# Transformer layer: two attentions, layer norms, 32 routed experts with overflow

A Trainium2 kernel in Tile, and a series of changes to it. Each change is traced through the code, then its result is given.

The kernel takes 256 tokens of 1024 features through input projections, two kinds of attention, output projections and a first layer norm, then through a top-4 routing over 32 experts and a second layer norm. Routing becomes one-hot matrices of capacity 64, with which the tensor engine gathers token columns from `h_perm`; tokens beyond the capacity are handled by a `tc.If` and `tc.For_i` block at `e == OVER`. The expert loop runs `up_proj`, `swiglu` and `down` for each expert, except that the last expert's down projection follows the loop in `half_down`; `combine` and, for the last two experts, `pair_combine` add the weighted results into four PSUM tiles `acc[t][k]` that stay open from `e == 2` until after the loop. The sync queue streams expert weights ahead into right-side SBUF pools, while the scalar and vector engines share the work of emptying PSUM. Tile orders the engines by tracked accesses and hands each tag's slots on as earlier tiles are released.

## The inputs

The reference program's inputs, by name, type and shape:

~~~text
x: float32 [1, 256, 1024]
w_in: float32 [1, 1024, 4360]
b_forget: float32 [1, 8]
sink: float32 [1, 2, 4]
w_proj_swa: float32 [1, 512, 1024]
w_proj_fox: float32 [1, 512, 1024]
w_out: float32 [1, 1024, 1024]
ln1_g: float32 [1, 1024]
ln1_b: float32 [1, 1024]
w_router: float32 [1, 1024, 32]
b_router: float32 [1, 32]
w_gate_up: float32 [1, 32, 1024, 2048]
b_gate_up: float32 [1, 32, 2048]
w_down: float32 [1, 32, 1024, 1024]
b_down: float32 [1, 32, 1024]
ln2_g: float32 [1, 1024]
ln2_b: float32 [1, 1024]
~~~

## The kernel

This version passes the check below. Parts that the changes do not touch are left out, as marked.

~~~python
import math
from contextlib import ExitStack
import numpy as np
import concourse.bass as bass
import concourse.tile as tile
from concourse import mybir
from concourse.bass import ds
F32 = mybir.dt.float32
F32R = mybir.dt.float32r
I32 = mybir.dt.int32
AF = mybir.ActivationFunctionType
OP = mybir.AluOpType
AX = mybir.AxisListType
ET = mybir.EngineType
PSUM = bass.MemoryType.PSUM
P = 128
D = 1024
T = 256
NE = 32
CAP = 64
NEXTRA = T // CAP - 1
NSLOT = 16
OVER = 12
REST = 10
SMALL = 20
EPS = 1e-5
ALPHA = 2.0 ** 0.25
BIG = 1.0e30
QA, KA, VA, QF, KF, VF, FL, GA, GF, WIN = 0, 512, 640, 768, 1280, 1792, 2304, 2312, 3336, 4360
def layer(tc, x, w_in, b_forget, sink, w_proj_swa, w_proj_fox, w_out, ln1_g, ln1_b, w_router, b_router,
          w_gate_up, b_gate_up, w_down, b_down, ln2_g, ln2_b, out):
    nc = tc.nc
    x, w_in, out = x[0], w_in[0], out[0]
    w_gate_up, w_down = w_gate_up[0], w_down[0]
    pe, act, dve, pool, sp = nc.tensor, nc.scalar, nc.vector, nc.gpsimd, nc.sync
    def row_bcast(ap, n):
        return bass.AP(tensor=ap.tensor, offset=ap.offset, ap=[[0, P], [1, n]])
    with ExitStack() as ctx:
        per = ctx.enter_context(tc.tile_pool(name="per", bufs=1))
        slot_of = [4, 5, 1, 0, 7, 8, 2, 3, 9, 6]
        small = ExitStack()
        slots = {i: small.enter_context(tc.tile_pool(name=f"slot{i}", bufs=1, side="right")) for i in reversed(slot_of)}
        ctx.enter_context(tc.manual_schedule())
        def slot_tile(i, dt=F32):
            return slots[i].tile([P, 4096], dt, name="w", tag="w")
        h_perm = per.tile([P, 2, 8, P], F32, name="h_perm")
        ident = per.tile([P, P], F32, name="ident")
        bT = per.tile([P, 8, 2, NE], F32, name="bT")
        iota_s = per.tile([P, CAP], F32, name="iota_s")
        posm = per.tile([P, 2, NE], F32, name="posm")
        gate = per.tile([P, 2, NE], F32, name="gate")
        novf = per.tile([1, 1], I32, name="novf")
        oexp = per.tile([1, NSLOT], I32, name="oexp")
        ooff = per.tile([P, NSLOT], F32, name="ooff")
        cnt = per.tile([P, NE], F32, name="cnt")
        ones = per.tile([P, P], F32, name="ones")
        eps = per.tile([P, 1], F32, name="eps")
        gcol = per.tile([P, 2, 8], F32, name="gcol")
        warm = per.tile([P, 1], F32, name="warm")
        tri = per.tile([P, P], F32, name="tri")
        alpha_i = per.tile([P, P], F32, name="alpha_i")
        gb = per.tile([P, 2, D], F32, name="gb")
        top = per.tile([P, 2, 8], F32, name="top")
        mask = per.tile([P, 2, NE], F32, name="mask")
        sel = per.tile([P, 2, 4, NE], F32, name="sel")
        def carve(tl, state, shape):
            n = int(np.prod(shape))
            v = tl[:, state[0]:state[0] + n]
            state[0] += n
            assert state[0] <= 4096
            names = "abcd"[:len(shape)]
            if len(shape) > 1:
                v = v.rearrange("p (" + " ".join(names) + ") -> p " + " ".join(names),
                                **{k: s for k, s in zip(names, shape)})
            return v
        flip = [0]
        def evac(dst, src, scale=None):
            flip[0] ^= 1
            if flip[0]:
                act.activation(dst, src, AF.Copy, scale=1.0 if scale is None else scale)
            elif scale is None:
                dve.tensor_copy(dst, src)
            else:
                dve.tensor_scalar(dst, src, scale, None, op0=OP.mult)
        def table(func):
            act.activation(warm, eps, func)
        def split(hi, lo, src):
            act.activation(hi, src, AF.Copy)
            dve.tensor_tensor(lo, src, hi.bitcast(F32), op=OP.subtract)
        items = [("G", 0, q) for q in range(4)]
        for e in range(1, NE):
            items += [("G", e, q) for q in range(4)] + [("D", e - 1, q) for q in range(2)]
        items += [("D", NE - 1, q) for q in range(2)]
        where, nxt, big = {}, [0], []
        def fetch(kind, e, q, r, n=1):
            src, m = (w_gate_up, 2) if kind == "G" else (w_down, 4)
            src = src[e].rearrange("a (p c) n -> p (a c) n", c=8)[:, m * q:m * q + m * n, :]
            sp.dma_start(r.rearrange("p (c n) -> p c n", c=m * n), src)
        def fetch_last(k, r):
            src = w_down[NE - 1].rearrange("(p c) n -> p c n", c=8)[:, :, 512 * k:512 * k + 512]
            dst = r.rearrange("p (c n) -> p c n", c=8)
            cuts = (0, 2, 4, 6, 7, 8) if k else (0, 4, 6, 7, 8)
            for c0, c1 in zip(cuts, cuts[1:]):
                sp.dma_start(dst[:, c0:c1], src[:, c0:c1])
        def big_tile():
            return big[nxt[0] // 2 % 5].tile([P, 2 * 4096], F32, name="ww", tag="ww")
        def load_next(n=1):
            while n > 0 and nxt[0] < len(items):
                i = nxt[0]
                kind, e, q = items[i]
                if i < SMALL:
                    where[kind, e, q] = slot_tile(slot_of[i % 10])
                    fetch(kind, slice(e, e + 1), q, where[kind, e, q])
                    m = 1
                else:
                    if not big:
                        small.close()
                        for u in reversed(range(5)):
                            big.append(ctx.enter_context(tc.tile_pool(name=f"two{u}", bufs=1, side="right")))
                        big.reverse()
                    r = big_tile()
                    for a in range(2):
                        where[kind, e, q + a] = r[:, 4096 * a:4096 * a + 4096]
                    if i + 2 < len(items):
                        fetch(kind, slice(e, e + 1), q, r, 2)
                    else:
                        for k in range(2):
                            fetch_last(k, where[kind, e, k])
                    m = 2
                nxt[0] += m
                n -= m
# ... lines 132 to 146 left out
        with tc.tile_pool(name="hd", bufs=1) as hd:
            x_sb = hd.tile([P, 2, D], F32, name="x_sb")
            for t in range(2):
                sp.dma_start(x_sb[:, t], x[t * P:(t + 1) * P])
            wr = hd.tile([P, 8, NE], F32, name="wr")
            brt = hd.tile([P, NE], F32, name="brt")
            lnr = hd.tile([16, P], F32, name="lnr")
            SUBS = [[(KA, 128)], [(VA, 128), (FL, 8)], [(QA, 128), (QA + 256, 128)], [(QA + 128, 128), (QA + 384, 128)]]
# ... lines 155 to 157 left out
            def load_in(i):
                r = waits[i % 3 if i < 12 else i % 2]
                n = sum(m for _, m in SUBS[i])
                raws[i] = []
                o = 0
                for n0, m in SUBS[i]:
                    dst = r[:, 8 * o:8 * (o + m)].rearrange("p (c n) -> p c n", n=m)
                    sp.dma_start(dst, w_in_v[:, :, n0:n0 + m])
                    raws[i].append(dst)
                    o += m
            p2_ctx = ExitStack()
            with ExitStack() as at_ctx:
                at_pool = ExitStack()
                at = at_pool.enter_context(tc.tile_pool(name="at", bufs=1))
                pjp = at_ctx.enter_context(tc.tile_pool(name="pj", bufs=2, space=PSUM))
                scp = at_ctx.enter_context(tc.tile_pool(name="sc", bufs=3, space=PSUM))
                tpp = at_ctx.enter_context(tc.tile_pool(name="tp", bufs=3, space=PSUM))
                for i in range(3):
                    load_in(i)
                jp = kf[:, 0, :P].bitcast(I32)
                pool.iota(jp, pattern=[[1, P]], base=0, channel_multiplier=-1)
                dve.tensor_scalar(ident, jp, 0.0, None, op0=OP.is_equal)
                dve.tensor_scalar(alpha_i, ident, ALPHA, None, op0=OP.mult)
                pool.iota(iota_s, pattern=[[1, CAP]], base=1, channel_multiplier=0,
                          allow_small_or_imprecise_dtypes=True)
                dve.memset(eps, EPS)
                pool.memset(ones, 1.0)
                bfb = at.tile([P, 8], F32, name="bfb")
                sp.dma_start(bfb, row_bcast(b_forget, 8))
                snk = at.tile([P, 8], F32, name="snk")
                sp.dma_start(snk, row_bcast(sink, 8))
                dve.tensor_scalar(tri, jp, 0.0, None, op0=OP.is_ge)
                neg1 = at.tile([P, P], F32R, name="neg1")
                act.activation(neg1, ones, AF.Copy, scale=-1.0)
                odd = at.tile([P, 2], F32, name="odd")
                bgu = s8[:2 * NE, 0:1024]
                for k in range(2):
                    sp.dma_start(bgu[NE * k:NE * k + NE], b_gate_up[0][:, 1024 * k:1024 * k + 1024])
                v = at.tile([P, 2, 640], F32, name="v")
                cau = at.tile([P, 2, P], F32, name="cau")
                swa = at.tile([P, 3, P], F32, name="swa")
                dve.tensor_scalar(cau[:, 1], jp, 0.0, -BIG, op0=OP.is_gt, op1=OP.mult)
                dve.tensor_scalar(swa[:, 1], jp, 0.0, BIG, op0=OP.is_le, op1=OP.mult)
                tmp = cau[:, 0]
                dve.tensor_scalar(tmp, jp, -1.0, None, op0=OP.mult)
                for b in (0, 2):
                    dve.tensor_sub(swa[:, b], tmp, cau[:, 1])
                dve.scalar_tensor_tensor(swa[:, 1], tmp, float(P), swa[:, 1], op0=OP.add, op1=OP.add)
                dve.memset(cau[:, 0], 0.0)
                dve.tensor_reduce(odd[:, 0:1], ident[:, 1::2], axis=AX.X, op=OP.add)
                dve.tensor_reduce(odd[:, 1:2], ident[:, 0::2], axis=AX.X, op=OP.add)
                LF = at.tile([P, 2, 2, P], F32, name="S", bufs=2)
                pool.memset(LF, 0.0)
                x_v = x_sb.rearrange("p t (i c) -> p t c i", c=8)
                def turn_x(t, c0):
                    pt = (tpp if t else pjp).tile([P, 4, P], F32, name="tp" if t else "pj")
                    for c in range(4):
                        pe.transpose(pt[:, c, :], x_v[:, t, c0 + c, :], ident)
                    cs = slice(c0, c0 + 4)
                    split(xh[:, cs, t * P:(t + 1) * P], xl[:, cs, t * P:(t + 1) * P], pt)
# ... lines 218 to 238 left out
                def projT(i, dst, scale=None):
                    hi, lo = hls[i]
                    n = hi.shape[2] // P
                    pt = pjp.tile([P, 2, T], F32, name="pj")
                    for j in range(n):
                        cs = slice(j * P, (j + 1) * P)
                        for c in range(8):
                            pe.matmul(pt[:, j, :], hi[:, c, cs], xh[:, c, :], start=c == 0, stop=False)
                            pe.matmul(pt[:, j, :], hi[:, c, cs], xl[:, c, :], start=False, stop=False)
                            pe.matmul(pt[:, j, :], lo[:, c, cs], xh[:, c, :], start=False, stop=c == 7)
                    evac(dst, pt if n > 1 else pt[:, 0], scale)
                def projN(i, dst):
                    hi, lo = hls[i]
                    n = hi.shape[2]
                    pt = pjp.tile([P, 2, 256], F32, name="pj")
# ... lines 254 to 261 left out
                fl = at.tile([P, 2, 8], F32, name="fl")
# ... lines 263 to 273 left out
                lf = at.tile([P, 2, 8], F32, name="lf")
                z, az, e1, u1, ln_u, d1, m1 = [at.tile([P, 2, 8], F32, name=f"lf{i}") for i in range(7)]
# ... lines 276 to 291 left out
                cum = at.tile([P, 2, 384], F32R, name="cum")
                cq = at.tile([P, 2, 8], F32, name="cq")
                def cums():
                    pt = tpp.tile([P, 2, T], F32, name="tp")
# ... lines 296 to 299 left out
                    hi = at.tile([P, 2, T], F32R, name="S", bufs=2)
                    act.activation(hi, pt, AF.Copy)
                    even = hi.bitcast(F32)
                    lo = at.tile([P, 2, T], F32, name="PT")
# ... lines 304 to 308 left out
                    pq = tpp.tile([P, 2, 8], F32, name="tp")
# ... lines 310 to 317 left out
                nsnk = at.tile([P, 8], F32, name="nsnk")
                dve.tensor_scalar(nsnk, snk, -1.0, None, op0=OP.mult)
                st, PTs = {}, {}
                PTb.append(at.tile([P, 2, 384], F32, name="PT"))
                def scores(i):
# ... lines 323 to 325 left out
                    sc = [scp.tile([P, 384], F32, name="sc") for _ in range(2)]
# ... lines 327 to 336 left out
                    S = at.tile([P, 2, 384], F32, name="S", bufs=2)
                    mx = at.tile([P, 2, 2], F32, name="mx", bufs=2)
                    sm = at.tile([P, 2, 2], F32, name="sm", bufs=2)
# ... lines 340 to 359 left out
                    if not fox:
                        es = at.tile([P, 2, 2], F32, name="es", bufs=2)
# ... lines 362 to 370 left out
                def transposes(i):
                    S, PT = st[i], PTb[i % 2]
                    for s in range(2):
                        pt = tpp.tile([P, 384], F32, name="tp")
                        for b in range(3):
                            pe.transpose(pt[:, b * P:(b + 1) * P], S[:, s, b * P:(b + 1) * P], ident)
                        act.activation(PT[:, s], pt, AF.Copy)
                    PTs[i] = PT
                def pv(i):
                    fox, j = divmod(i, 4)
                    PT = PTs[i]
                    yt = tpp.tile([P, T], F32, name="tp")
                    for b, (o0, o1, c0) in enumerate(((0, 256, 0), (128, 256, 256))):
                        for s in range(2):
                            vc = 128 + 64 * (2 * j + s) if fox else 64 * s
                            pe.matmul(yt[64 * s:64 * s + 64, o0:o1], v[:, b, vc:vc + 64],
                                      PT[:, s, c0:c0 + o1 - o0], start=b == 0, stop=b == 1)
                    split(yh[:, fox, j], yl[:, fox, j], yt)
                hl, more2 = {}, []
                def split_u(u):
# ... lines 391 to 394 left out
                    if 4 < u < 9:
                        w_r = more[:, 1024 * (u - 5):1024 * (u - 4)].rearrange("p (k n) -> p k n", k=2)
                    elif u > 23 and u % 2 == 0:
                        if u == 24:
                            more2.append(slot_tile(9, F32R))
                        w_r = more2[0][:, 512 * (u - 24):512 * (u - 22)].rearrange("p (k n) -> p k n", k=2)
                    else:
                        w_r = p2.tile([P, 2, 512], F32R, name="w_r", bufs=5)
# ... lines 403 to 406 left out
                for i in range(10):
# ... lines 408 to 419 left out
                    if i == 0:
                        pt = tpp.tile([P, 8, 2 * NE], F32, name="tp")
                        for c in range(8):
                            pe.transpose(pt[:, c, :], bgu.rearrange("e (p c) -> e c p", c=8)[:, c, :],
                                         ident[:2 * NE, :2 * NE])
                        act.activation(bT.rearrange("p c k e -> p c (k e)"), pt, AF.Copy)
                        cums()
                        sp.dma_start(wr, w_router[0].rearrange("(c p) e -> p c e", c=8))
                        for k, g in enumerate((ln1_g, ln1_b)):
                            sp.dma_start(lnr[8 * k:8 * k + 8], g[0].rearrange("(c p) -> c p", c=8))
                            sp.dma_start(gcol[:, k], g[0].rearrange("(p c) -> p c", c=8))
                        sp.dma_start(brt, row_bcast(b_router, NE))
                        sp.dma_start(gb[:, 0], row_bcast(ln1_g, D))
                        sp.dma_start(gb[:, 1], row_bcast(ln1_b, D))
                        load_next(2)
                    if i == 7:
                        wpa, wpf = [slot_tile(n).rearrange("p (u n) -> p u n", n=D) for n in (1, 0)]
                        wps = w_proj_swa[0].rearrange("(k j p) n -> k p j n", k=2, p=64)
                        for k in range(2):
                            sp.dma_start(wpa[64 * k:64 * k + 64], wps[k])
                        sp.dma_start(wpf, w_proj_fox[0].rearrange("(j p) n -> p j n", p=P))
                    if i > 7:
                        if i == 8:
                            wo = [slot_tile(2 + k).rearrange("p (u n) -> p u n", n=D) for k in range(2)]
                        sp.dma_start(wo[i - 8], w_out[0].rearrange("(k c p) n -> k p c n", p=P, k=2)[i - 8])
                    if i == 8:
                        at_pool.close()
                        p2 = p2_ctx.enter_context(tc.tile_pool(name="p2", bufs=1))
# ... lines 448 to 455 left out
            xp = ctx.enter_context(tc.tile_pool(name="xp", bufs=2, space=PSUM))
            gp = ctx.enter_context(tc.tile_pool(name="gp", bufs=2, space=PSUM))
            accp = ctx.enter_context(tc.tile_pool(name="acc", bufs=1, space=PSUM))
            def acc_tiles():
                return [[accp.tile([P, 512], F32, name=f"acc{t}{k}") for k in range(2)] for t in range(2)]
            wb = hd.tile([P, 8, NE], F32, name="wb")
            gnat = hd.tile([P, 2, 8], F32, name="gnat")
            sums = hd.tile([P, 2, NE], F32, name="sums")
            lower = acc_tiles()
            banks = {(0, n0): lower[n0 // 2][n0 % 2] for n0 in range(4)}
            for i in range(2):
                banks[1, i] = gp.tile([P, 512], F32, name="G")
                banks[1, 2 + i] = xp.tile([P, 512], F32, name="X")
            def mix_lo(n0):
                ns = slice(2 * n0, 2 * n0 + 2)
                dve.tensor_tensor(xl[:, ns], raw_f[:, ns], xh[:, ns].bitcast(F32), op=OP.subtract)
# ... lines 472 to 498 left out
            mv = hd.tile([P, 2, 2], F32, name="mv")
            stt = [hd.tile([P, 2, 6], F32, name=f"stt{t}") for t in range(2)]
            rs = hd.tile([P, 2], F32, name="rs")
            nm = hd.tile([P, 2], F32, name="nm")
            OH0 = hd.tile([P, 2, 2, CAP], F32, name="OH0")
            tix = hd.tile([P, 2, 8], mybir.dt.uint32, name="tix")
            iota_e = hd.tile([P, NE], F32, name="iota_e")
            lgN = hd.tile([P, 2, NE], F32, name="lgN")
            shf = hd.tile([P, 2, NE], F32, name="shf")
            pool.iota(iota_e, pattern=[[1, NE]], base=0, channel_multiplier=0, allow_small_or_imprecise_dtypes=True)
            def out_proj(c, t, k):
                ts = slice(t * P, (t + 1) * P)
                hi, lo = hl[16 + 2 * c + k]
                for a, w in ((xh, hi), (xh, lo), (xl, hi)):
                    pe.matmul(po[t][k], a[:, c, ts], w, start=c == 0 and a is xh and w is hi, stop=c == 7 and a is xl)
            def residual(t, k):
                ks = slice(512 * k, 512 * k + 512)
                dve.scalar_tensor_tensor(r[:, t, ks], r[:, t, ks], ALPHA, po[t][k], op0=OP.mult, op1=OP.add)
                dve.bn_stats(stt[t][:, k], r[:, t, ks])
                if k:
                    dve.bn_aggr(mv[:, t], stt[t])
                    act.activation(rs[:, t:t + 1], mv[:, t, 1:2], AF.Sqrt, bias=eps)
            def shift(t):
                dve.reciprocal(rs[:, t:t + 1], rs[:, t:t + 1])
                dve.scalar_tensor_tensor(nm[:, t:t + 1], mv[:, t, 0:1], -1.0, rs[:, t:t + 1], op0=OP.mult, op1=OP.mult)
                dve.scalar_tensor_tensor(shf[:, t], sums[:, 0], nm[:, t:t + 1], sums[:, 1], op0=OP.mult, op1=OP.add)
            def normed(t):
                for k in range(2):
                    act.activation(h_perm[:, t].rearrange("p c i -> p i c")[:, 64 * k:64 * k + 64],
                                   r[:, t, 512 * k:512 * k + 512].rearrange("p (i c) -> p i c", c=8),
                                   AF.Identity, bias=nm[:, t:t + 1], scale=rs[:, t:t + 1])
            hT = {}
            def turn(t, k, eng):
                pt = gp.tile([P, 4, P], F32, name="G")
                for c in range(4):
                    pe.transpose(pt[:, c, :], r[:, t, (4 * k + c) * P:(4 * k + c + 1) * P], ident)
                hT[t, k] = p2.tile([P, 4, P], F32, name="hT", bufs=2)
                if eng is act:
                    act.activation(hT[t, k], pt, AF.Copy)
                else:
                    dve.tensor_copy(hT[t, k], pt)
            lg = {}
            def logits(t, k):
                if k == 0:
                    lg[t] = accp.tile([P, NE], F32, name="acc00")
                for c in range(4):
                    pe.matmul(lg[t], hT[t, k][:, c, :], wr[:, 4 * k + c, :], start=k + c == 0, stop=k == 1 and c == 3)
            def choice(t):
                dve.scalar_tensor_tensor(lgN[:, t], lg[t], rs[:, t:t + 1], shf[:, t], op0=OP.mult, op1=OP.add)
                dve.max(top[:, t], lgN[:, t])
                dve.max_index(tix[:, t], top[:, t], lgN[:, t])
                shp = [P, 4, NE]
                dve.tensor_tensor(sel[:, t], iota_e[:, None, :].to_broadcast(shp),
                                  tix[:, t, :4, None].to_broadcast(shp), op=OP.is_equal)
                dve.tensor_reduce(mask[:, t], sel[:, t].rearrange("p k e -> p e k"), axis=AX.X, op=OP.add)
            def positions(t):
                pt = accp.tile([P, NE], F32, name="acc01")
                if t:
                    pe.matmul(pt, ones, mask[:, 0], start=True, stop=False)
                pe.matmul(pt, tri, mask[:, t], start=not t, stop=True)
                dve.tensor_mul(posm[:, t], pt, mask[:, t])
                dve.tensor_tensor(OH0[:, t], iota_s[:, None, :].to_broadcast([P, 2, CAP]),
                                  posm[:, t, 0:2, None].to_broadcast([P, 2, CAP]), op=OP.is_equal)
            def gather0(t, h):
                for c in range(4):
                    pe.matmul(pg[h][:, c, :], h_perm[:, t, 4 * h + c, :], OH0[:, t].rearrange("p a s -> p (a s)"),
                              start=t == 0 and c == 0, stop=t == 1 and c == 3)
            for c in range(4):
# ... lines 567 to 570 left out
                if c == 0:
                    pt = gp.tile([P, 16], F32, name="G")
# ... lines 573 to 578 left out
                if c == 2:
                    pt = gp.tile([P, 2 * NE], F32, name="G")
# ... lines 581 to 608 left out
            pg = [xp.tile([P, 4, 2 * CAP], F32, name="X") for _ in range(2)]
# ... lines 610 to 621 left out
            gather0(1, 1)
            acc = acc_tiles()
            p2_ctx.close()
        with tc.tile_pool(name="mo", bufs=1) as mo:
            b_dn = mo.tile([NE, D], F32, name="rows")
            act.dma_start(b_dn, b_down[0])
            mo.tile([P, 8, P], F32, name="G_sb")
            for _ in range(2):
                mo.tile([P, 4, 2, CAP], F32, name="tb", bufs=2)
            xTs, GTs, aTs, Ds = {}, {}, {}, {}
            NB = NEXTRA * NE
            lst = mo.tile([P, 2, NSLOT], F32, name="lst")
            def overflow_list():
                w = mo.tile([P, 5, NB], F32, name="aT", bufs=2)
                incl, ovf, hit, num = w[:, 0], w[:, 1], w[:, 2], w[:, 3:5]
                nth = mo.tile([P, 1], F32, name="nth")
                found = mo.tile([P, 2], F32, name="found")
                pool.iota(nth, pattern=[[0, 1]], base=1, channel_multiplier=1, allow_small_or_imprecise_dtypes=True)
                pool.iota(num[:, 0], pattern=[[0, NEXTRA], [1, NE]], base=0, channel_multiplier=0,
                          allow_small_or_imprecise_dtypes=True)
                pool.iota(num[:, 1], pattern=[[CAP, NEXTRA], [0, NE]], base=CAP, channel_multiplier=0,
                          allow_small_or_imprecise_dtypes=True)
                for b in range(NEXTRA):
                    dve.tensor_scalar(ovf[:, NE * b:NE * b + NE], cnt, float(CAP * (b + 1)), None, op0=OP.is_gt)
                dve.tensor_tensor_scan(incl, ones[:, :NB], ovf, 0.0, op0=OP.mult, op1=OP.add)
                dve.tensor_copy(novf, incl[0:1, NB - 1:NB])
                dve.scalar_tensor_tensor(hit, incl, nth, ovf, op0=OP.is_equal, op1=OP.mult)
                dve.tensor_mul(num, num, hit[:, None, :].to_broadcast([P, 2, NB]))
                dve.tensor_reduce(found, num, axis=AX.X, op=OP.add)
                shp = [P, 2, NSLOT]
                dve.tensor_tensor(lst, ident[:, None, :NSLOT].to_broadcast(shp), found[:, :, None].to_broadcast(shp),
                                  op=OP.mult)
            def overflow_offsets():
                pt = xp.tile([P, 2, NSLOT], F32, name="X")
                pe.matmul(pt, ones, lst, start=True, stop=True)
                dve.tensor_copy(oexp, pt[0:1, 0])
                act.activation(ooff, pt[:, 1], AF.Copy)
            def onehot(g):
                OH = mo.tile([P, 2, 2, CAP], F32, name="OH")
                shp = [P, 2, 2, CAP]
                dve.tensor_tensor(OH, iota_s[:, None, None, :].to_broadcast(shp),
                                  posm[:, :, 2 * g:2 * g + 2, None].to_broadcast(shp), op=OP.is_equal)
                return OH
            def gather(g, OH, c0):
                if c0 == 0:
                    xTs[g] = mo.tile([P, 8, 2, CAP], F32, name="xTe", bufs=2)
                pt = xp.tile([P, 4, 2 * CAP], F32, name="X")
                for c in range(4):
                    for t in range(2):
                        pe.matmul(pt[:, c, :], h_perm[:, t, c0 + c, :], OH[:, t].rearrange("p a s -> p (a s)"),
                                  start=t == 0, stop=t == 1)
                dve.tensor_copy(xTs[g][:, c0:c0 + 4].rearrange("p c a s -> p c (a s)"), pt)
            def weighted(pos, gcol):
                OHg = mo.tile([P, 2, 2, CAP], F32, name="OHg")
                for t in range(2):
                    dve.tensor_scalar(OHg[:, t], iota_s[:, None, :].to_broadcast([P, 2, CAP]), pos[:, t],
                                      gcol[:, t], op0=OP.is_equal, op1=OP.mult)
                return OHg
            def paired(e):
                OHg = mo.tile([P, 2, 2, CAP], F32, name="OHg")
                for i in range(2):
                    for t in range(2):
                        dve.tensor_scalar(OHg[:, t, i], iota_s, posm[:, t, e + i:e + i + 1], gate[:, t, e + i:e + i + 1],
                                          op0=OP.is_equal, op1=OP.mult)
                return OHg
            def scatter(OHg):
                GT = mo.tile([P, T], F32, name="GT", bufs=2)
                pt = xp.tile([P, T], F32, name="X")
                for t in range(2):
                    pe.transpose(pt[:, t * P:(t + 1) * P], OHg[:, t].rearrange("p k s -> p (k s)"), ident)
                act.activation(GT, pt, AF.Copy)
                return GT
            def up_proj(xT_e, weights):
                G = [gp.tile([P, 512], F32, name="G") for _ in range(2)]
                for c in range(8):
                    if c % 2 == 0:
                        w = weights("G", c // 2).rearrange("p (c n) -> p c n", c=2)
                    for hf in range(2):
                        for k in range(2):
                            n0 = k * 1024 + hf * 512
                            pe.matmul(G[hf][64 * k:64 * k + 64, :], xT_e[:, c, :], w[:, c % 2, n0:n0 + 512],
                                      start=c == 0, stop=c == 7)
                G_sb = mo.tile([P, 8, P], F32, name="G_sb")
                for hf in range(2):
                    dst = G_sb.rearrange("q c p -> q p c")[:, 64 * hf:64 * hf + 64]
                    src = G[hf].rearrange("q (p c) -> q p c", c=8)
                    if hf:
                        dve.tensor_copy(dst, src)
                    else:
                        act.activation(dst, src, AF.Copy)
                return G_sb
            def swiglu(G_sb, bias):
                aT = mo.tile([P, 8, CAP], F32, name="aT", bufs=2)
                for c0 in (0, 4):
                    pt = xp.tile([P, 4, 2, CAP], F32, name="X")
                    for c in range(4):
                        pe.transpose(pt[:, c].rearrange("p k s -> p (k s)"), G_sb[:, c0 + c, :], ident)
                    tb = mo.tile([P, 4, 2, CAP], F32, name="tb", bufs=2)
                    sg = mo.tile([P, 4, CAP], F32, name="sg", bufs=2)
                    dve.tensor_tensor(tb, pt, bias[:, c0:c0 + 4, :, None].to_broadcast([P, 4, 2, CAP]), op=OP.add)
                    dve.tensor_scalar(tb, tb, 7.0, None, op0=OP.min)
                    act.activation(sg, tb[:, :, 0, :], AF.Sigmoid, scale=1.702)
                    dve.tensor_scalar(tb[:, :, 1, :], tb[:, :, 1, :], -7.0, 1.0, op0=OP.max, op1=OP.add)
                    dve.tensor_mul(tb[:, :, 1, :], tb[:, :, 1, :], tb[:, :, 0, :])
                    dve.tensor_mul(aT[:, c0:c0 + 4], tb[:, :, 1, :], sg)
                return aT
            def down(aT, weights):
                pt = xp.tile([P, 512], F32, name="X")
                for c in range(8):
                    if c % 4 == 0:
                        w = weights("D", c // 4).rearrange("p (c n) -> p c n", c=4)
                    for k in range(2):
                        pe.matmul(pt[64 * k:64 * k + 64, :], aT[:, c, :], w[:, c % 4, k * 512:(k + 1) * 512],
                                  start=c == 0, stop=c == 7)
                return pt
            def halves(pt):
                D_sb = mo.tile([P, 512], F32, name="D_sb")
                act.activation(D_sb[:, :256], pt[:, :256], AF.Copy)
                dve.tensor_copy(D_sb[:, 256:], pt[:, 256:])
                return D_sb
            def stacked(dst, pt):
                n = dst.shape[1] // 2
                act.activation(dst[:, :n], pt[0][:64, :n], AF.Copy)
                dve.tensor_copy(dst[:, n:], pt[1][64:, :n])
            def combine(GT, D_sb, first=False):
                for t in range(2):
                    for k in range(2):
                        r = slice(64 * k, 64 * k + 64)
                        pe.matmul(acc[t][k], GT[r, t * P:(t + 1) * P], D_sb[r, :], start=first, stop=False)
            def overflow():
                w2 = big_tile()
                ws = [w2[:, 4096 * i:4096 * i + 4096] for i in range(2)]
                with tc.For_i(0, n_ov, 1) as i:
                    e = nc.values_load(oexp[0:1, ds(i, 1)], engines=(ET.SP, ET.DVE), min_val=0, max_val=NE - 1)
                    def weights(kind, q):
                        fetch(kind, ds(e, 1), q, ws[q % 2])
                        return ws[q % 2]
                    pos = mo.tile([P, 2, 1], F32, name="opos")
                    gcol = mo.tile([P, 2, 1], F32, name="ogate")
                    bcol = mo.tile([P, 8, 2], F32, name="obias")
                    dve.tensor_tensor(pos, posm[:, :, ds(e, 1)], ooff[:, None, ds(i, 1)].to_broadcast([P, 2, 1]),
                                      op=OP.subtract)
                    dve.tensor_copy(gcol, gate[:, :, ds(e, 1)])
                    dve.tensor_copy(bcol[:, :, :, None], bT[:, :, :, ds(e, 1)])
                    OH = mo.tile([P, 2, CAP], F32, name="sg", bufs=2)
                    xT_e = mo.tile([P, 8, P], F32, name="G_sb")[:, :, :CAP]
                    for t in range(2):
                        dve.tensor_scalar(OH[:, t], iota_s, pos[:, t], None, op0=OP.is_equal)
                    pt = xp.tile([P, 8, CAP], F32, name="X")
                    for c in range(8):
                        for t in range(2):
                            pe.matmul(pt[:, c, :], h_perm[:, t, c, :], OH[:, t], start=t == 0, stop=t == 1)
                    dve.tensor_copy(xT_e, pt)
                    aT = swiglu(up_proj(xT_e, weights), bcol)
                    GT = scatter(weighted(pos, gcol))
                    combine(GT, halves(down(aT, weights)))
            def ln2_rows(rows):
                for a in range(2):
                    for k in range(2):
                        cs = slice(512 * k, 512 * k + 512)
                        pt = xp.tile([P, 512], F32, name="X")
                        pe.matmul(pt, ones[NE * a:NE * a + 1, :], rows[NE * a:NE * a + 1, cs], start=True, stop=True)
                        act.activation(gb[:, a, cs], pt, AF.Copy)
            xTs[0] = mo.tile([P, 8, 2, CAP], F32, name="xTe", bufs=2)
            for c in range(8):
                dst, src = xTs[0][:, c].rearrange("p a s -> p (a s)"), pg[c // 4][:, c % 4]
                if c < 4:
                    dve.tensor_scalar(dst, src, gcol[:, 0, c:c + 1], gcol[:, 1, c:c + 1], op0=OP.mult, op1=OP.add)
                else:
                    act.activation(dst, src, AF.Identity, scale=gcol[:, 0, c:c + 1], bias=gcol[:, 1, c:c + 1])
            gx = mo.tile([P, 2, 4], F32, name="gx")
            gs = mo.tile([P, 2], F32, name="gs")
# ... lines 794 to 798 left out
            for t in range(2):
                dve.tensor_scalar(gx[:, t], gx[:, t], gs[:, t:t + 1], None, op0=OP.mult)
                dve.tensor_mul(sel[:, t], sel[:, t], gx[:, t, :, None].to_broadcast([P, 4, NE]))
                dve.tensor_reduce(gate[:, t], sel[:, t].rearrange("p k e -> p e k"), axis=AX.X, op=OP.add)
            for a, op in ((0, OP.mult), (1, OP.add)):
                for t in range(2):
                    dve.tensor_tensor(h_perm[:, t], h_perm[:, t], gb[:, a].rearrange("p (i c) -> p c i", c=8), op=op)
            last = NE - 1
            hv = h_perm.rearrange("p t c i -> p t i c")
            for e in range(NE):
                g = e // 2
                if e < last - 1:
                    OHg = weighted(posm[:, :, e:e + 1], gate[:, :, e:e + 1])
                if e % 2 == 0 and e + 2 <= last:
                    OH = onehot(g + 1)
                if e == last - 1:
                    GTs[e] = scatter(paired(e))
                G_sb = up_proj(xTs[g][:, :, e % 2, :], lambda kind, q: where[kind, e, q])
                load_next({2: 0, 3: 10, OVER: 2}.get(e, 4))
                if e > 1 and e != OVER + 1:
                    combine(GTs[e - 2], Ds[e - 2], e == 2)
                if e == REST + 1:
                    ln2_rows(rows)
                if e == REST:
                    pt = xp.tile([P, T], F32, name="X")
                    for t in range(2):
                        pe.transpose(pt[:NE, t * P:(t + 1) * P], gate[:, t], ident)
                    gateT = mo.tile([NE, T], F32, name="sg", bufs=2)
                    act.activation(gateT, pt[:NE], AF.Copy)
                    for t in range(2):
                        for k in range(2):
                            pe.matmul(acc[t][k], alpha_i, hv[:, t, 64 * k:64 * k + 64, :], start=False, stop=False)
                    for t in range(2):
                        for k in range(2):
                            pe.matmul(acc[t][k], gateT[:, t * P:(t + 1) * P], b_dn[:, k * 512:(k + 1) * 512],
                                      start=False, stop=False)
                    rows = mo.tile([NE + 1, D], F32, name="rows")
                    act.dma_start(rows[0:1], ln2_g)
                    act.dma_start(rows[NE:], ln2_b)
                if e < last - 1:
                    GTs[e] = scatter(OHg)
                if 2 * (g + 1) <= last:
                    gather(g + 1, OH, 4 * (e % 2))
                if e == last - 1:
                    pair = mo.tile([P, D], F32, name="rows")
                aTs[e] = swiglu(G_sb, bT[:, :, :, e])
                if e == last:
                    table(AF.Sqrt)
                if e:
                    pt = down(aTs[e - 1], lambda kind, q: where[kind, e - 1, q])
                    load_next(0 if e == 2 else 2)
                    if e < last:
                        Ds[e - 1] = halves(pt)
                    else:
                        stacked(pair[:64], [pt, pt])
                if e == 0:
                    pt = xp.tile([P, NE], F32, name="X")
                    for t in range(2):
                        pe.matmul(pt, ones, mask[:, t], start=t == 0, stop=t == 1)
                    act.activation(cnt, pt, AF.Copy)
                    overflow_list()
                if e == OVER:
                    overflow_offsets()
                    combine(GTs[e - 1], Ds[e - 1])
                    n_ov = nc.values_load(novf, min_val=0, max_val=NSLOT - 1)
                    with tc.If(n_ov > 0):
                        overflow()
                    load_next(2)
            y = big_tile()[:, :2 * D].rearrange("p (t n) -> p t n", t=2)
            mv = mo.tile([P, 2, 2], F32, name="mv2")
            rs = mo.tile([P, 2], F32, name="rs2")
            nm = mo.tile([P, 1], F32, name="nm2")
            stt = mo.tile([P, 2, 2, 6], F32, name="stt2")
            cs = [slice(512 * k, 512 * k + 512) for k in range(2)]
            def stats(t, k):
                dve.bn_stats(stt[:, t, k], acc[t][k])
                if k == 1:
                    dve.bn_aggr(mv[:, t], stt[:, t])
                    act.activation(rs[:, t:t + 1], mv[:, t, 1:2], AF.Sqrt, bias=eps)
            def half_down(k, pt, c0, c1):
                w = where["D", last, k].rearrange("p (c n) -> p c n", c=8)
                for c in range(c0, c1):
                    for j in range(2):
                        pe.matmul(pt[j][64 * j:64 * j + 64, :256], aTs[last][:, c, :], w[:, c, 256 * j:256 * j + 256],
                                  start=c == 0, stop=c == 7)
                if c1 == 8:
                    stacked(pair[64:, 512 * k:512 * k + 512], pt)
            def pair_combine(k):
                for t in range(2):
                    pe.matmul(acc[t][k], GTs[last - 1][:, t * P:(t + 1) * P], pair[:, 512 * k:512 * k + 512],
                              start=False, stop=True)
            half_down(0, [gp.tile([P, 512], F32, name="G") for _ in range(2)], 0, 8)
            pt = [xp.tile([P, 512], F32, name="X") for _ in range(2)]
# ... lines 892 to 897 left out
            def scaled(t, k):
                dve.scalar_tensor_tensor(y[:, t, cs[k]], acc[t][k], mv[:, t, 0:1], gb[:, 0, cs[k]],
                                         op0=OP.subtract, op1=OP.mult)
            def shifted(t, k):
                dve.scalar_tensor_tensor(y[:, t, cs[k]], y[:, t, cs[k]], rs[:, t:t + 1], gb[:, 1, cs[k]],
                                         op0=OP.mult, op1=OP.add)
                sp.dma_start(out[t * P:(t + 1) * P, cs[k]], y[:, t, cs[k]])
# ... lines 905 to 918 left out
_INS = ['x', 'w_in', 'b_forget', 'sink', 'w_proj_swa', 'w_proj_fox', 'w_out', 'ln1_g', 'ln1_b', 'w_router', 'b_router',
        'w_gate_up', 'b_gate_up', 'w_down', 'b_down', 'ln2_g', 'ln2_b']
_OUTS = [((1, T, D), 'float32')]
def kernel(**inputs):
# ... lines 923 to 929 left out
    for name in _INS:
        a = _np.ascontiguousarray(inputs[name])
        arrays[f"in_{name}_dram"] = a
        args.append(nc.dram_tensor(f"in_{name}_dram", a.shape, _mybir.dt.from_np(a.dtype), kind="ExternalInput").ap())
    for i, (shape, dtype) in enumerate(_OUTS):
        dt = _mybir.dt.from_np(_np.dtype(dtype))
        args.append(nc.dram_tensor(f"out_{i}_dram", shape, dt, kind="ExternalOutput").ap())
# ... lines 937 to 941 left out
~~~

## The check

Each version is built for the chip and then run in the instruction-level simulator with its race detector on. The run must end, and the outputs must be finite and agree with the reference within bounds. A version can fail by a data race (a PSUM bank conflict among them), a semaphore race, a deadlock, NaN or inf, wrong values, a read of memory that it has not written, or a refusal by the build. The simulator fills memory that was never written with NaN and refuses most reads of bytes that still belong to an earlier tile. Tile gives a tile its slot at its first write; tiles of one tag take their slots in the order in which the code first writes them, while other ready work may be reordered; a deadlock over slots is found when the kernel is built.

## Change 1, to the kernel above

~~~diff
--- before.py
+++ after.py
@@ -747,7 +747,7 @@
                 for t in range(2):
                     for k in range(2):
                         r = slice(64 * k, 64 * k + 64)
-                        pe.matmul(acc[t][k], GT[r, t * P:(t + 1) * P], D_sb[r, :], start=first, stop=False)
+                        pe.matmul(acc[t][k], GT[r, t * P:(t + 1) * P], D_sb[r, :], start=False, stop=False)
             def overflow():
                 w2 = big_tile()
                 ws = [w2[:, 4096 * i:4096 * i + 4096] for i in range(2)]
~~~

The change makes every matmul in `combine` pass `start=False`, so that the `first` argument, still given at `e == 2`, no longer has any effect. Two things are to be checked: whether the first `combine` into each `acc[t][k]` finds a bank where it overwrites or adds to zero, and whether every later matmul into `acc` adds only to sums that belong to this `acc`.

`lg[t] = accp.tile([P, NE], F32, name="acc00")` and `acc[0][0]` carry the same tag in `accp`, which has `bufs=1`, so they share one PSUM bank. `logits` starts its group with `start=k + c == 0`, which clears the bank's written-bits, and its matmuls then set them on columns 0 to 31. `choice` only reads `lg[t]` with the vector engine. The Trainium skill's PSUM page says that only the tensor engine changes these bits, and that a matmul without the first flag adds wherever a bit is set.

The first access to `acc[0][0]` is the `combine` at `e == 2`, with `t` and `k` both 0. It now passes `start=False` over 512 columns. On 32 of them the bits are set, so the matmul reads old logits, bytes of an earlier tile, to add to them.

The later matmuls into `acc` also pass `start=False` and would keep those logits in the sum. A chip would compute wrong values; the simulator refuses the read itself.

Verdict: it reads memory that it has not written, or goes out of bounds.

Result: the version read memory that it had not written, or went out of bounds.

~~~text
RuntimeError: Attempt to read data for psum tensor acc00_2199 (id: 90) accessed memory that's potentially conflicting with
  - acc00_2147 (line 543, 
~~~

## Change 2, to the kernel above

~~~diff
--- before.py
+++ after.py
@@ -58,7 +58,6 @@
         gcol = per.tile([P, 2, 8], F32, name="gcol")
         warm = per.tile([P, 1], F32, name="warm")
         tri = per.tile([P, P], F32, name="tri")
-        alpha_i = per.tile([P, P], F32, name="alpha_i")
         gb = per.tile([P, 2, D], F32, name="gb")
         top = per.tile([P, 2, 8], F32, name="top")
         mask = per.tile([P, 2, NE], F32, name="mask")
@@ -177,7 +176,6 @@
                 jp = kf[:, 0, :P].bitcast(I32)
                 pool.iota(jp, pattern=[[1, P]], base=0, channel_multiplier=-1)
                 dve.tensor_scalar(ident, jp, 0.0, None, op0=OP.is_equal)
-                dve.tensor_scalar(alpha_i, ident, ALPHA, None, op0=OP.mult)
                 pool.iota(iota_s, pattern=[[1, CAP]], base=1, channel_multiplier=0,
                           allow_small_or_imprecise_dtypes=True)
                 dve.memset(eps, EPS)
@@ -743,11 +741,11 @@
                 n = dst.shape[1] // 2
                 act.activation(dst[:, :n], pt[0][:64, :n], AF.Copy)
                 dve.tensor_copy(dst[:, n:], pt[1][64:, :n])
-            def combine(GT, D_sb, first=False):
+            def combine(GT, D_sb):
                 for t in range(2):
                     for k in range(2):
                         r = slice(64 * k, 64 * k + 64)
-                        pe.matmul(acc[t][k], GT[r, t * P:(t + 1) * P], D_sb[r, :], start=first, stop=False)
+                        pe.matmul(acc[t][k], GT[r, t * P:(t + 1) * P], D_sb[r, :], start=False, stop=False)
             def overflow():
                 w2 = big_tile()
                 ws = [w2[:, 4096 * i:4096 * i + 4096] for i in range(2)]
@@ -816,7 +814,7 @@
                 G_sb = up_proj(xTs[g][:, :, e % 2, :], lambda kind, q: where[kind, e, q])
                 load_next({2: 0, 3: 10, OVER: 2}.get(e, 4))
                 if e > 1 and e != OVER + 1:
-                    combine(GTs[e - 2], Ds[e - 2], e == 2)
+                    combine(GTs[e - 2], Ds[e - 2])
                 if e == REST + 1:
                     ln2_rows(rows)
                 if e == REST:
@@ -825,9 +823,6 @@
                         pe.transpose(pt[:NE, t * P:(t + 1) * P], gate[:, t], ident)
                     gateT = mo.tile([NE, T], F32, name="sg", bufs=2)
                     act.activation(gateT, pt[:NE], AF.Copy)
-                    for t in range(2):
-                        for k in range(2):
-                            pe.matmul(acc[t][k], alpha_i, hv[:, t, 64 * k:64 * k + 64, :], start=False, stop=False)
                     for t in range(2):
                         for k in range(2):
                             pe.matmul(acc[t][k], gateT[:, t * P:(t + 1) * P], b_dn[:, k * 512:(k + 1) * 512],
~~~

The change removes `alpha_i`, its matmuls into `acc` at `e == REST`, and the `first` argument of `combine`, whose matmuls now all use `start=False`. Two things are to be checked: whether `ALPHA` times the normed rows in `h_perm` still reaches `acc` before `stats` reads it, and whether the first `combine` into each `acc[t][k]` takes in nothing left in its bank.

The removed matmuls multiplied `alpha_i` by `hv[:, t, 64 * k:64 * k + 64, :]` and added the scaled rows at `e == REST`. The printed matmuls into `acc` that remain are `combine`, the product of `gateT` and `b_dn`, and `pair_combine`. They bring expert outputs and gated biases; `h_perm` enters them only as gathered expert input. The residual term is therefore lost, a fault of values that shows once outputs are compared.

The other place is reached during the run, at `e == 2`. `acc[0][0]` has the tag `acc00` with `bufs=1`, the bank that `lg[t]` held. The matmuls of `logits` left written-bits set on columns 0 to 31, and the vector reads in `choice` do not clear them.

`combine(GTs[e - 2], Ds[e - 2])` opens with `t` and `k` both 0 and `start=False`. On those 32 columns the matmul must add, so it reads logits of the earlier tile. The simulator refuses this read, eight experts before `REST`; a chip would add the logits in.

Verdict: it reads memory that it has not written, or goes out of bounds.

Result: the version read memory that it had not written, or went out of bounds.

~~~text
RuntimeError: Attempt to read data for psum tensor acc00_2197 (id: 90) accessed memory that's potentially conflicting with
  - acc00_2145 (line 541, 
~~~

## Change 3, to the kernel above

~~~diff
--- before.py
+++ after.py
@@ -59,7 +59,6 @@
         warm = per.tile([P, 1], F32, name="warm")
         tri = per.tile([P, P], F32, name="tri")
         alpha_i = per.tile([P, P], F32, name="alpha_i")
-        gb = per.tile([P, 2, D], F32, name="gb")
         top = per.tile([P, 2, 8], F32, name="top")
         mask = per.tile([P, 2, NE], F32, name="mask")
         sel = per.tile([P, 2, 4, NE], F32, name="sel")
@@ -429,8 +428,6 @@
                             sp.dma_start(lnr[8 * k:8 * k + 8], g[0].rearrange("(c p) -> c p", c=8))
                             sp.dma_start(gcol[:, k], g[0].rearrange("(p c) -> p c", c=8))
                         sp.dma_start(brt, row_bcast(b_router, NE))
-                        sp.dma_start(gb[:, 0], row_bcast(ln1_g, D))
-                        sp.dma_start(gb[:, 1], row_bcast(ln1_b, D))
                         load_next(2)
                     if i == 7:
                         wpa, wpf = [slot_tile(n).rearrange("p (u n) -> p u n", n=D) for n in (1, 0)]
@@ -623,9 +620,9 @@
             acc = acc_tiles()
             p2_ctx.close()
         with tc.tile_pool(name="mo", bufs=1) as mo:
-            b_dn = mo.tile([NE, D], F32, name="rows")
-            act.dma_start(b_dn, b_down[0])
-            mo.tile([P, 8, P], F32, name="G_sb")
+            ln1 = [mo.tile([P, D], F32, name="rows"), mo.tile([P, D], F32, name="G_sb")]
+            act.dma_start(ln1[0], row_bcast(ln1_g, D))
+            act.dma_start(ln1[1], row_bcast(ln1_b, D))
             for _ in range(2):
                 mo.tile([P, 4, 2, CAP], F32, name="tb", bufs=2)
             xTs, GTs, aTs, Ds = {}, {}, {}, {}
@@ -776,12 +773,14 @@
                     GT = scatter(weighted(pos, gcol))
                     combine(GT, halves(down(aT, weights)))
             def ln2_rows(rows):
+                gb = h_perm.rearrange("p t c i -> p t (c i)")
                 for a in range(2):
                     for k in range(2):
                         cs = slice(512 * k, 512 * k + 512)
                         pt = xp.tile([P, 512], F32, name="X")
                         pe.matmul(pt, ones[NE * a:NE * a + 1, :], rows[NE * a:NE * a + 1, cs], start=True, stop=True)
                         act.activation(gb[:, a, cs], pt, AF.Copy)
+                return gb
             xTs[0] = mo.tile([P, 8, 2, CAP], F32, name="xTe", bufs=2)
             for c in range(8):
                 dst, src = xTs[0][:, c].rearrange("p a s -> p (a s)"), pg[c // 4][:, c % 4]
@@ -802,7 +801,9 @@
                 dve.tensor_reduce(gate[:, t], sel[:, t].rearrange("p k e -> p e k"), axis=AX.X, op=OP.add)
             for a, op in ((0, OP.mult), (1, OP.add)):
                 for t in range(2):
-                    dve.tensor_tensor(h_perm[:, t], h_perm[:, t], gb[:, a].rearrange("p (i c) -> p c i", c=8), op=op)
+                    dve.tensor_tensor(h_perm[:, t], h_perm[:, t], ln1[a].rearrange("p (i c) -> p c i", c=8), op=op)
+            b_dn = mo.tile([NE, D], F32, name="rows")
+            act.dma_start(b_dn, b_down[0])
             last = NE - 1
             hv = h_perm.rearrange("p t c i -> p t i c")
             for e in range(NE):
@@ -813,12 +814,9 @@
                     OH = onehot(g + 1)
                 if e == last - 1:
                     GTs[e] = scatter(paired(e))
+                    gb = ln2_rows(rows)
                 G_sb = up_proj(xTs[g][:, :, e % 2, :], lambda kind, q: where[kind, e, q])
                 load_next({2: 0, 3: 10, OVER: 2}.get(e, 4))
-                if e > 1 and e != OVER + 1:
-                    combine(GTs[e - 2], Ds[e - 2], e == 2)
-                if e == REST + 1:
-                    ln2_rows(rows)
                 if e == REST:
                     pt = xp.tile([P, T], F32, name="X")
                     for t in range(2):
@@ -848,7 +846,7 @@
                     pt = down(aTs[e - 1], lambda kind, q: where[kind, e - 1, q])
                     load_next(0 if e == 2 else 2)
                     if e < last:
-                        Ds[e - 1] = halves(pt)
+                        combine(GTs[e - 1], halves(pt), e == 1)
                     else:
                         stacked(pair[:64], [pt, pt])
                 if e == 0:
@@ -859,7 +857,6 @@
                     overflow_list()
                 if e == OVER:
                     overflow_offsets()
-                    combine(GTs[e - 1], Ds[e - 1])
                     n_ov = nc.values_load(novf, min_val=0, max_val=NSLOT - 1)
                     with tc.If(n_ov > 0):
                         overflow()
~~~

The change loads the `ln1` rows into tiles tagged `rows` and `G_sb`, lets `ln2_rows` write into `h_perm` at `e == last - 1`, and combines each of experts 0 to 29 right after its `down`. Two things are to be checked: whether every read of `h_perm` as activations precedes the writes of `ln2_rows`, and whether each `rows` tile has its last read before the next one's first write.

`gather` runs under `if 2 * (g + 1) <= last:`; with `last` 31 its final call is at `e` 29. The `alpha_i` matmuls read `hv` at `e` 10, and `overflow` reads `h_perm` at `e` 12. `ln2_rows` writes at `e` 30: four activations of 512 columns fill all 2 × 1024 elements, and Tile makes them wait for those reads. `scaled` and `shifted` use the returned view after the loop.

Tag `rows` has one slot and four tiles. `ln1[0]` is read by the `h_perm` products before `act.dma_start(b_dn, b_down[0])`; `b_dn` is read at `e` 10 before the DMAs into `rows`; `rows` is read by `ln2_rows` at `e` 30; `pair` is first written by `stacked` at `e` 31. `ln1[1]` is read before `up_proj` first writes `G_sb`.

`combine` at `e` 1 to 30 takes experts 0 to 29 once each, and `e == 1` starts every bank. `GT` has two slots, and `GTs[e - 1]` is read in iteration `e`, before `GTs[e + 1]`, or at `e` 12 the `GT` of `overflow`, is written.

Verdict: it passes the check.

Result: the version passed the check.

## Change 4, to the kernel above

~~~diff
--- before.py
+++ after.py
@@ -803,8 +803,12 @@
             for a, op in ((0, OP.mult), (1, OP.add)):
                 for t in range(2):
                     dve.tensor_tensor(h_perm[:, t], h_perm[:, t], gb[:, a].rearrange("p (i c) -> p c i", c=8), op=op)
+            hv = h_perm.rearrange("p t c i -> p t i c")
+            for t in range(2):
+                for k in range(2):
+                    act.activation(acc[t][k].rearrange("p (i c) -> p i c", c=8), hv[:, t, 64 * k:64 * k + 64], AF.Copy,
+                                   scale=ALPHA)
             last = NE - 1
-            hv = h_perm.rearrange("p t c i -> p t i c")
             for e in range(NE):
                 g = e // 2
                 if e < last - 1:
~~~

The change has the scalar engine write `ALPHA` times `hv` into every `acc[t][k]` before the expert loop, and defines `hv` earlier. Two things are to be checked: whether `ALPHA` times `hv` counts exactly once in `acc` after the `combine` at `e == 2` and the `alpha_i` matmuls, and whether each `acc` bank is free of its earlier tiles when the activation writes it.

Each new activation writes 64 × 8 = 512 columns of one `acc[t][k]`, a whole fp32 bank. The next access to these tiles is `combine(GTs[e - 2], Ds[e - 2], e == 2)`, whose four matmuls pass `start=True`. By the Trainium skill's PSUM page, such a matmul clears the bank's bits and overwrites the data it addresses, here all 128 partitions by 512 columns. The activation's values vanish there. At `e == REST` the `alpha_i` matmuls add `ALPHA` times `hv` with `start=False`, so the term counts once. `hv` is the same view, defined a few lines sooner.

The activation is now the first write of each `acc` tile, so the slot must be free there. `choice` reads `lg[t]` and `positions` reads its own `pt`; both yield the masks and positions behind `gather0(1, 1)`, which stands before `acc = acc_tiles()`. `residual` reads `po[t][k]` into `r`, from which `normed` makes the `h_perm` rows the activation reads. No printed line below `acc = acc_tiles()` reads `lower`, `lg` or `po` again, so Tile can hand their slots on. Tile orders the scalar write before the tensor-engine overwrite, so the bank sees one engine at a time.

Verdict: it passes the check.

Result: the version passed the check.
